# A change to a kernel

A Trainium2 kernel in Tile. Each change is traced through the code before it is run; then its result is given, and at the end why.

## The inputs

From the reference program:

~~~python
D_MODEL = 1024
BATCH = 1
SEQ = 512
DEPTH = 2
HEAD_DIM = 64
A_Q_HEADS = 8
A_KV_HEADS = 2
A_BLOCK = 128
WINDOW = 128
ROPE_THETA = 10000.0
B_HEADS = 8
GRID_W = 64
NA_MAX_KH = 8
NA_KW = 16
NA_QBLOCK_W = 16
NA_SPAN_W = 2 * NA_KW
A_Q_DIM = A_Q_HEADS * HEAD_DIM
A_KV_DIM = A_KV_HEADS * HEAD_DIM
B_DIM = B_HEADS * HEAD_DIM
ATTN_IN = A_Q_DIM + 2 * A_KV_DIM + 3 * B_DIM
ATTN_OUT = A_Q_DIM + B_DIM
SSM_D_INNER = 2 * D_MODEL
SSM_HEAD_DIM = 64
SSM_HEADS = SSM_D_INNER // SSM_HEAD_DIM
SSM_GROUPS = 8
SSM_STATE = 128
SSM_CONV = 5
SSM_CHUNK = 128
SSM_CONV_DIM = SSM_D_INNER + 2 * SSM_GROUPS * SSM_STATE
SSM_IN = SSM_D_INNER + SSM_CONV_DIM + 2 * SSM_HEADS
D_FF = 4 * D_MODEL
DN_ALPHA = (2 * DEPTH) ** 0.25
DN_BETA = (8 * DEPTH) ** -0.25
LN_EPS = 1e-5
RMS_EPS = 1e-5
NEG_INF = -1e30
N_ATTN_LAYERS = (DEPTH + 1) // 2
N_SSM_LAYERS = DEPTH // 2
kernel_name = "hybrid_window_natten_ssd_encoder"
_drawn_inputs = setup_inputs
def setup_inputs(seed: int = 0) -> dict:
    key = jax.random.key(seed)
    ks = jax.random.split(key, 20)
    f32 = jnp.float32
    nrm = lambda k, shp, sc: jax.random.normal(k, shp, f32) * sc
    dt0 = jnp.exp(jax.random.uniform(ks[9], (N_SSM_LAYERS, 2 * SSM_HEADS), f32,
                                     jnp.log(1e-3), jnp.log(1e-1)))
    return {
        "x": nrm(ks[0], (BATCH, SEQ, D_MODEL), 1.0),
        "attn_w_in": nrm(ks[1], (N_ATTN_LAYERS, D_MODEL, ATTN_IN), D_MODEL ** -0.5),
        "attn_sink": nrm(ks[2], (N_ATTN_LAYERS, A_Q_HEADS), 1.0),
        "attn_rpb": nrm(ks[3], (N_ATTN_LAYERS, B_HEADS, 2 * NA_MAX_KH - 1, 2 * NA_KW - 1), 0.1),
        "attn_w_out": nrm(ks[4], (N_ATTN_LAYERS, ATTN_OUT, D_MODEL), ATTN_OUT ** -0.5 * DN_BETA),
        "ssm_w_in": nrm(ks[5], (N_SSM_LAYERS, D_MODEL, SSM_IN), D_MODEL ** -0.5),
        "ssm_conv_w": nrm(ks[6], (N_SSM_LAYERS, SSM_CONV, SSM_CONV_DIM), SSM_CONV ** -0.5),
        "ssm_conv_b": nrm(ks[7], (N_SSM_LAYERS, SSM_CONV_DIM), 0.02),
        "ssm_dt_bias": dt0 + jnp.log(-jnp.expm1(-dt0)),
        "ssm_A_log": jnp.log(jax.random.uniform(ks[10], (N_SSM_LAYERS, 2, SSM_HEADS), f32, 1.0, 16.0)),
        "ssm_D": 1.0 + nrm(ks[11], (N_SSM_LAYERS, SSM_HEADS), 0.05),
        "ssm_norm_w": 1.0 + nrm(ks[12], (N_SSM_LAYERS, SSM_D_INNER), 0.05),
        "ssm_w_out": nrm(ks[13], (N_SSM_LAYERS, SSM_D_INNER, D_MODEL), SSM_D_INNER ** -0.5 * DN_BETA),
        "mlp_w1": nrm(ks[14], (DEPTH, D_MODEL, D_FF), D_MODEL ** -0.5),
        "mlp_w2": nrm(ks[15], (DEPTH, D_FF, D_MODEL), D_FF ** -0.5 * DN_BETA),
        "ln1_g": 1.0 + nrm(ks[16], (DEPTH, D_MODEL), 0.05),
        "ln1_b": nrm(ks[17], (DEPTH, D_MODEL), 0.02),
        "ln2_g": 1.0 + nrm(ks[18], (DEPTH, D_MODEL), 0.05),
        "ln2_b": nrm(ks[19], (DEPTH, D_MODEL), 0.02),
    }
def setup_inputs(seed=0):
    import zlib
    import numpy as np
    out = dict(_drawn_inputs(seed))
    spreads = {}
    factors = {'attn_sink': 8.0,
     'attn_rpb': 8.0,
     'ssm_conv_b': 5.224,
     'ssm_D': 6.158,
     'ssm_norm_w': 3.328}
    for name, (base, spread) in spreads.items():
        noise = np.random.default_rng([zlib.crc32(name.encode()), seed]).standard_normal(out[name].shape)
        drawn = base * np.exp(spread * noise) if base else spread * noise
        out[name] = __import__('jax').numpy.asarray(drawn.astype(out[name].dtype))
    for name, factor in factors.items():
        out[name] = (out[name] * factor).astype(out[name].dtype)
    return out
~~~

## The kernel

This version passes the check below. Parts that the changes do not touch are left out, as marked.

~~~python
from contextlib import ExitStack
import numpy as np
import concourse.bass as bass
import concourse.tile as tile
from concourse import mybir
from concourse._compat import with_exitstack
F32 = mybir.dt.float32
F32R = mybir.dt.float32r
AF = mybir.ActivationFunctionType
ALU = mybir.AluOpType
PSUM = bass.MemoryType.PSUM
DRAM = bass.MemoryType.DRAM
P = 128
T = 512
D = 1024
NT = T // P
KD = D // P
NEG = -1.0e30
ALPHA = 4.0 ** 0.25
LN_EPS = 1e-5
RMS_EPS = 1e-5
QSCALE = 0.125
G = 8
NA_START = (0, 8, 24, 32)
NA_TYPE = (0, 1, 1, 2)
NA_OFF = (16, 8, 0)
LN_EXP_SET = "natural_log_exp_and_others"
_INS = [
# ... lines 29 to 32 left out
class Weights:
    def __init__(self, nc, pool, sources, ahead):
        self.nc = nc
        self.pools = [pool]
        self.ahead = ahead
        self.sources = sources
        self.ready = []
        self.turn = 0
        self.at = 0
    def prepare(self):
# ... lines 43 to 50 left out
        raw = pool.tile([P, 1024], F32, name="w_raw")
        hi = pool.tile([P, 1024], F32R, name="w_hi")
        lo = pool.tile([P, 1024], F32R, name="w_lo")
# ... lines 54 to 57 left out
    def next(self):
        while len(self.ready) < self.ahead + 1 and self.at < len(self.sources):
            self.prepare()
        return self.ready.pop(0)
class Slots:
    def __init__(self, pool):
        self.pool = pool
    def hi(self, dtype=F32R):
        return self.pool.tile([P, T], dtype, name="hi")
    def lo(self, dtype=F32R):
        return self.pool.tile([P, T], dtype, name="lo")
@with_exitstack
def tile_encoder_trunk(ctx: ExitStack, tc: tile.TileContext, a: dict, out: bass.AP, stop=None):
    nc = tc.nc
    PE, ACT, DVE, POOL = nc.tensor, nc.scalar, nc.vector, nc.gpsimd
    const = ctx.enter_context(tc.tile_pool(name="const", bufs=1))
    slots_a = Slots(ctx.enter_context(tc.tile_pool(name="slots_a", bufs=8)))
    slots_b = Slots(ctx.enter_context(tc.tile_pool(name="slots_b", bufs=8)))
    w_pool = ctx.enter_context(tc.tile_pool(name="w", bufs=4))
    dram = ctx.enter_context(tc.tile_pool(name="scratch", bufs=1, space=DRAM))
    mmps = ctx.enter_context(tc.tile_pool(name="mmps", bufs=4, space=PSUM))
    def mm_bank():
        t = mmps.tile([P, 512], F32, name="mm")
        return t
    def banks_of(stack, counts):
        pools = {n: stack.enter_context(tc.tile_pool(name=f"ps_{n}", bufs=c, space=PSUM))
                 for n, c in counts.items()}
        def bank(name):
            return pools[name].tile([P, 512], F32, name=name)
        return bank
    def bc(ap, shape):
        return ap.broadcast_to(shape)
    sources = []
# ... lines 91 to 103 left out
    ident = const.tile([P, P], F32)
    trif = const.tile([P, P], F32)
    trib = const.tile([P, P], F32)
    half = const.tile([P, 1], F32)
    xh = [slots_a.hi() for _ in range(KD)]
    xl = [slots_a.lo() for _ in range(KD)]
    xT_view = a["xT"].rearrange("(k p) t -> k p t", p=P)
    weights.prepare()
    with tc.tile_pool(name="xload", bufs=KD) as xload:
        for k in range(KD):
            raw = xload.tile([P, T], F32, name="xraw")
# ... lines 115 to 121 left out
    ones = const.tile([P, P], F32)
    DVE.memset(ones, 1.0)
    def split3(ps, lhs_h, lhs_l, rhs_h, rhs_l, first, last):
        PE.matmul(ps, lhs_h, rhs_h, start=first, stop=False)
        PE.matmul(ps, lhs_h, rhs_l, start=False, stop=False)
        PE.matmul(ps, lhs_l, rhs_h, start=False, stop=last)
    def project(ps, chunk, xh, xl, cols=slice(0, T), m=P):
        wh = chunk[0][:, :KD * m].rearrange("p (k m) -> p k m", k=KD)
        wl = chunk[1][:, :KD * m].rearrange("p (k m) -> p k m", k=KD)
        for k in range(KD):
            split3(ps[:m, cols], wh[:, k, :], wl[:, k, :], xh[k][:, cols], xl[k][:, cols],
                   k == 0, k == KD - 1)
    def project_halves(n, xh, xl, m=P):
        chunks = [weights.next() for _ in range(n)]
        banks = [mm_bank() for _ in range(n)]
        for hf in range(2):
            for ck, ps in zip(chunks, banks):
                project(ps, ck, xh, xl, slice(hf * 256, hf * 256 + 256), m)
        return banks
    def split_out(src, hi, lo):
        ACT.activation(hi, src, AF.Copy)
        DVE.tensor_tensor(lo, src, hi.bitcast(F32), op=ALU.subtract)
    class Main:
        def __init__(self, stack, li, load_from, x_slots, h_slots):
            self.x_slots, self.h_slots = x_slots, h_slots
            self.res_pool = stack.enter_context(tc.tile_pool(name=f"res{li}", bufs=1))
            self.w2 = None
            self.tmp = stack.enter_context(tc.tile_pool(name=f"lntmp{li}", bufs=2))
            self.lnp = stack.enter_context(tc.tile_pool(name=f"lnp{li}", bufs=1))
            self.bank = banks_of(stack, {"b": 2, "t": 2})
            self.res = [self.res_pool.tile([P, D], F32, name=f"res{t}") for t in range(NT)]
            for t in range(NT):
                nc.sync.dma_start(out=self.res[t], in_=load_from[t * P:(t + 1) * P, :])
        def more_weights(self, bufs):
            self.w2_ctx = tc.tile_pool(name="w2", bufs=bufs)
            weights.pools = [w_pool, self.w2_ctx.__enter__()]
            weights.turn = 0
        def fewer_weights(self):
            weights.pools = [w_pool]
            self.w2_ctx.__exit__(None, None, None)
        def load_ln(self, row):
            self.g = self.lnp.tile([P, D], F32, name="ln_g")
            self.b = self.lnp.tile([P, D], F32, name="ln_b")
            nc.sync.dma_start(out=self.g, in_=a["ln"][2 * row:2 * row + 1, :].partition_broadcast(P))
            nc.sync.dma_start(out=self.b, in_=a["ln"][2 * row + 1:2 * row + 2, :].partition_broadcast(P))
        def sweep(self, yh, yl, scale_res, finish):
            n = len(yh)
            for hf in range(2):
# ... lines 170 to 182 left out
                for t in range(NT):
# ... lines 184 to 195 left out
                    if finish is not None:
                        if hf == 0:
                            if t == 0:
                                self.stats = [self.tmp.tile([P, 2, 6], F32, name=f"stats{i}")
# ... lines 200 to 204 left out
        def norm(self, t):
            mv = self.tmp.tile([P, 2], F32, name="mv")
            DVE.bn_aggr(mv, self.stats[t])
            ve = self.tmp.tile([P, 1], F32, name="ve")
            DVE.tensor_scalar(ve, mv[:, 1:2], LN_EPS, None, op0=ALU.add)
            rstd = self.tmp.tile([P, 1], F32, name="rstd")
            POOL.tensor_tensor(rstd, ve, half, op=ALU.pow)
            shift = self.tmp.tile([P, 1], F32, name="shift")
            DVE.scalar_tensor_tensor(shift, mv[:, 0:1], -1.0, rstd, op0=ALU.mult, op1=ALU.mult)
            for hf in range(2):
                cols = slice(hf * 512, hf * 512 + 512)
                r = self.res[t][:, cols]
                u = self.tmp.tile([P, 512], F32, name="ln_u")
# ... lines 218 to 223 left out
        def new_xT(self):
            self.xh = [self.x_slots.hi() for _ in range(KD)]
            self.xl = [self.x_slots.lo() for _ in range(KD)]
        def transpose(self, t):
            ts = slice(t * P, t * P + P)
            for kk in range(KD // 4):
                ps = self.bank("t")
                for j in range(4):
                    k = kk * 4 + j
                    PE.transpose(ps[:, j * P:j * P + P], self.res[t][:, k * P:k * P + P], ident)
                for j in range(4):
                    k = kk * 4 + j
                    ACT.activation(self.xh[k][:, ts], ps[:, j * P:j * P + P], AF.Copy)
                    DVE.tensor_tensor(self.xl[k][:, ts], ps[:, j * P:j * P + P],
                                      self.xh[k][:, ts].bitcast(F32), op=ALU.subtract)
        def mlp(self, layer, finish):
            xh, xl = self.xh, self.xl
            for q in range(4):
                hh, hl = [], []
                def act(ps):
                    r = self.tmp.tile([P, T], F32, name="relu")
                    s = self.tmp.tile([P, T], F32, name="sq")
                    h1, h2 = self.h_slots.hi(), self.h_slots.lo()
                    ACT.activation(r, ps, AF.Relu)
                    ACT.activation(h1, r, AF.Square)
                    DVE.tensor_tensor(s, r, r, op=ALU.mult)
                    DVE.tensor_tensor(h2, s, h1.bitcast(F32), op=ALU.subtract)
                    hh.append(h1)
                    hl.append(h2)
# ... lines 253 to 264 left out
    def attention(stack):
        ap = stack.enter_context(tc.tile_pool(name="att", bufs=1))
        wk = stack.enter_context(tc.tile_pool(name="attw", bufs=2))
        bank = banks_of(stack, {"o": 1, "s": 2, "t": 1})
        cos = ap.tile([P, T], F32)
        sin = ap.tile([P, T], F32)
        amask = ap.tile([P, 384], F32)
        nmask = ap.tile([P, 3, 32], F32)
        sink = ap.tile([P, 8], F32)
        nsink = ap.tile([P, 8], F32)
# ... lines 275 to 280 left out
        def rope(ps):
            sw = wk.tile([P, T], F32, name="sw", bufs=1)
            for q, s in enumerate((1, 0, 3, 2)):
                ACT.activation(sw[32 * q:32 * q + 32, :], ps[32 * s:32 * s + 32, :], AF.Copy)
            r = wk.tile([P, T], F32, name="rot", bufs=1)
            DVE.tensor_tensor(r, ps, cos, op=ALU.mult)
            POOL.tensor_tensor(sw, sw, sin, op=ALU.mult)
            DVE.tensor_tensor(r, r, sw, op=ALU.add)
            return r
        def stack_q(src):
            res = []
            for e in range(2):
                s = slice(64 * e, 64 * e + 64)
                o = slice(64 - 64 * e, 128 - 64 * e)
                st = wk.tile([P, T], F32R, name="qst", bufs=4)
                ACT.activation(st[s, :], src[s, :], AF.Copy, scale=QSCALE)
                DVE.scalar_tensor_tensor(st[o, :], src[s, :], QSCALE, st[s, :].bitcast(F32),
                                         op0=ALU.mult, op1=ALU.subtract)
                res.append(st)
            return res
        def stack_k(src, e):
            s = slice(64 * e, 64 * e + 64)
            o = slice(64 - 64 * e, 128 - 64 * e)
            kh = wk.tile([P, T], F32R, name="kh", bufs=4)
            kl = wk.tile([P, T], F32R, name="kl", bufs=4)
            ACT.activation(kh[s, :], src[s, :], AF.Copy)
            ACT.activation(kh[o, :], src[s, :], AF.Copy)
            DVE.tensor_tensor(kl[s, :], src[s, :], kh[s, :].bitcast(F32), op=ALU.subtract)
            DVE.tensor_tensor(kl[o, :], src[s, :], kh[s, :].bitcast(F32), op=ALU.subtract)
            return kh, kl
        def proj():
            ps = mm_bank()
            project(ps, weights.next(), xh, xl)
            return ps
        ops = []
        def finish_pair(o_ps):
            h1, h2 = slots_b.hi(), slots_b.lo()
            split_out(o_ps, h1, h2)
            ops.append((h1, h2))
        vb_d = dram.tile([T, 512], F32, name="vb_d")
        banks = [mm_bank() for _ in range(NT)]
# ... lines 322 to 334 left out
        vj = [ap.tile([P, 2, 512], F32, name=f"vj{j}") for j in range(4)]
# ... lines 336 to 345 left out
        vaT = wk.tile([P, T], F32, name="vaT", bufs=1)
# ... lines 347 to 350 left out
        va = ap.tile([P, NT, P], F32)
        ACT.activation(va.rearrange("p c d -> p (c d)"), v_ps, AF.Copy)
        def attend_a(pair):
# ... lines 354 to 357 left out
            for n in range(NT):
# ... lines 359 to 362 left out
                rm = wk.tile([P, 2], F32, name="rm", bufs=4)
                sm = []
                for e in range(2):
# ... lines 366 to 368 left out
                    s = wk.tile([P, 384], F32, name="s", bufs=4)
# ... lines 370 to 373 left out
                nm = wk.tile([P, 2], F32, name="nm", bufs=4)
                DVE.scalar_tensor_tensor(nm, rm, -1.0, nsink[:, hs], op0=ALU.mult, op1=ALU.min)
                es = wk.tile([P, 2], F32, name="es", bufs=4)
                DVE.tensor_tensor(es, sink[:, hs], nm, op=ALU.add)
                ACT.activation(es, es, AF.Exp)
                den = wk.tile([P, 2], F32, name="den", bufs=4)
# ... lines 380 to 382 left out
                rc = wk.tile([P, 2], F32, name="rc", bufs=4)
# ... lines 384 to 386 left out
                for e in range(2):
                    POOL.tensor_tensor(sm[e][:, :w], sm[e][:, :w], bc(rc[:, e:e + 1], [P, w]), op=ALU.mult)
                    t_ps = bank("t")
                    for i in range(len(blocks)):
                        PE.transpose(t_ps[:, i * P:i * P + P], sm[e][:, i * P:i * P + P], ident)
                    pt = wk.tile([P, 512], F32, name="pt", bufs=4)
                    ACT.activation(pt[:, :w], t_ps[:, :w], AF.Copy)
                    pts.append(pt)
                for i, b in enumerate(blocks):
                    for e in range(2):
                        PE.matmul(o_ps[64 * e:64 * e + 64, n * P:n * P + P], va[:, b, kv:kv + 64],
                                  pts[e][:, i * P:i * P + P], start=(i == 0), stop=(i == len(blocks) - 1))
            finish_pair(o_ps)
        for pair in range(4):
            attend_a(pair)
        def attend_b(pair):
# ... lines 403 to 405 left out
            qb = wk.tile([P, T], F32, name="rot", bufs=1)
# ... lines 407 to 410 left out
            for e in range(2):
                raw = wk.tile([P, 8, 48], F32, name="rpb", bufs=2)
                nc.sync.dma_start(out=raw.rearrange("p r w -> p (r w)"), in_=a["rpb"][2 * pair + e])
                row = []
                for ty in range(3):
                    bt = wk.tile([P, 8, 32], F32, name=f"bias{ty}", bufs=2)
                    POOL.tensor_tensor(bt, raw[:, :, NA_OFF[ty]:NA_OFF[ty] + 32],
                                       bc(nmask[:, ty:ty + 1, :], [P, 8, 32]), op=ALU.add)
                    row.append(bt)
                bias.append(row)
            o_ps = bank("o")
            o_v = o_ps.rearrange("p (r c) -> p r c", c=64)
            for j in range(4):
                s_ps = bank("s")
                rm = wk.tile([P, 2], F32, name="rm", bufs=4)
                nm = wk.tile([P, 2], F32, name="nm", bufs=4)
                den = wk.tile([P, 2], F32, name="den", bufs=4)
                rc = wk.tile([P, 2], F32, name="rc", bufs=4)
                s = wk.tile([P, 512], F32, name="sb", bufs=3)
                for e in range(2):
                    kh, kl = ks[e]
                    q_ap = qs[e][:, j * P:j * P + P]
                    es = slice(256 * e, 256 * e + 256)
                    for i, kk in enumerate((kh, kl)):
                        PE.matmul(s_ps[:, es], q_ap,
                                  kk.rearrange("p (r c) -> p r c", c=64)[:, :, NA_START[j]:NA_START[j] + 32],
                                  start=(i == 0), stop=(i == 1))
                    DVE.tensor_tensor_reduce(
                        s[:, es], s_ps[:, es], bias[e][NA_TYPE[j]].rearrange("p r c -> p (r c)"),
                        1.0, NEG, ALU.add, ALU.max, rm[:, e:e + 1])
                DVE.tensor_scalar(nm, rm, -1.0, None, op0=ALU.mult)
                for e in range(2):
                    es = slice(256 * e, 256 * e + 256)
                    ACT.activation(s[:, es], s[:, es], AF.Exp, bias=nm[:, e:e + 1], accum_out=den[:, e:e + 1])
                DVE.reciprocal(rc, den)
                POOL.tensor_tensor(s.rearrange("p (e k) -> p e k", e=2), s.rearrange("p (e k) -> p e k", e=2),
                                   bc(rc.unsqueeze(2), [P, 2, 256]), op=ALU.mult)
                t_ps = bank("t")
                for i in range(4):
                    PE.transpose(t_ps[:, i * P:i * P + P], s[:, i * P:i * P + P], ident)
                pt = wk.tile([P, 512], F32, name="pt", bufs=4)
                ACT.activation(pt, t_ps, AF.Copy)
                for kt in range(2):
                    for e in range(2):
                        h = 2 * pair + e
                        PE.matmul(o_v[64 * e:64 * e + 64, :, 16 * j:16 * j + 16],
                                  vj[j][:, kt, 64 * h:64 * h + 64],
                                  pt[:, 256 * e + kt * P:256 * e + kt * P + P],
                                  start=(kt == 0), stop=(kt == 1))
            finish_pair(o_ps)
        for pair in range(4):
            attend_b(pair)
        return [o[0] for o in ops], [o[1] for o in ops]
    def ssd(stack, xh, xl):
        sp = stack.enter_context(tc.tile_pool(name="ssd", bufs=1))
        wk = stack.enter_context(tc.tile_pool(name="ssdw", bufs=2))
        bank = banks_of(stack, {"y": 2, "aux": 2})
        cw = sp.tile([P, 32, 5], F32)
        cb_ = sp.tile([P, 32], F32)
        dsk = sp.tile([P, 16], F32)
        nw = sp.tile([P, 16], F32)
        dtb = sp.tile([64, 1], F32)
        alog = sp.tile([64, 1], F32)
        nc.sync.dma_start(out=cw, in_=a["conv_w"].rearrange("p (i k) -> p i k", k=5))
        nc.sync.dma_start(out=cb_, in_=a["conv_b"])
        nc.sync.dma_start(out=dsk, in_=a["d_skip"])
        nc.sync.dma_start(out=nw, in_=a["norm_w"])
        nc.sync.dma_start(out=dtb, in_=a["dt_bias"])
        nc.sync.dma_start(out=alog, in_=a["a_log"])
        reps = sp.tile([P, 1], F32)
        DVE.memset(reps, RMS_EPS)
        dt_tok = sp.tile([P, NT, 64], F32)
        ac_tok = sp.tile([P, NT, 64], F32)
        wdec = sp.tile([P, NT, 64], F32)
        cdec = sp.tile([P, 2, 2, 32], F32)
        ac_d = dram.tile([64, T], F32, name="ac_d")
        def dt_part(ps):
            def tmp(shape=(64, T)):
                t = wk.tile([P, T], F32, name="cv", bufs=10)
                return t[:shape[0], :shape[1]]
            u = tmp()
            ACT.activation(u, ps[:64, :], AF.Identity, bias=dtb)
            e = tmp()
            DVE.scalar_tensor_tensor(e, u, -1.0, u, op0=ALU.mult, op1=ALU.max)
            ACT.activation(e, e, AF.Exp, scale=-1.0)
            w = tmp()
            DVE.tensor_scalar(w, e, 1.0, None, op0=ALU.add)
            d = tmp()
            DVE.scalar_tensor_tensor(d, w, -1.0, e, op0=ALU.add, op1=ALU.subtract)
            rw = tmp()
            DVE.reciprocal(rw, w)
            DVE.tensor_tensor(d, d, rw, op=ALU.mult)
            ACT.activation(w, w, AF.Ln)
            DVE.tensor_tensor(w, w, d, op=ALU.subtract)
            dt = e
            DVE.scalar_tensor_tensor(dt, u, 0.0, w, op0=ALU.max, op1=ALU.add)
            an = sp.tile([64, 1], F32)
            ACT.activation(an, alog, AF.Exp)
            DVE.tensor_scalar(an, an, -1.0, None, op0=ALU.mult)
            at = tmp()
            DVE.tensor_scalar(at, dt, an, None, op0=ALU.mult)
            dps, aps = bank("aux"), bank("aux")
            for c in range(NT):
                PE.transpose(dps[:, c * 64:c * 64 + 64], dt[:, c * P:c * P + P], ident[:64, :64])
                PE.transpose(aps[:, c * 64:c * 64 + 64], at[:, c * P:c * P + P], ident[:64, :64])
            DVE.tensor_copy(dt_tok.rearrange("p c h -> p (c h)"), dps[:, :256])
            a_tok = tmp((P, 256)).rearrange("p (c h) -> p c h", c=NT)
            DVE.tensor_copy(a_tok.rearrange("p c h -> p (c h)"), aps[:, :256])
            cps = bank("aux")
            for c in range(NT):
                cs = slice(c * P, c * P + P)
                PE.matmul(cps[0:32, cs], a_tok[:, c, 0:32], trif, start=True, stop=True)
                PE.matmul(cps[32:64, cs], a_tok[:, c, 32:64], trib, start=True, stop=True)
            acT = tmp()
            ACT.activation(acT, cps[:64, :], AF.Copy)
            nc.sync.dma_start(out=ac_d, in_=acT)
            tps = bank("aux")
            for c in range(NT):
                PE.transpose(tps[:, c * 64:c * 64 + 64], acT[:, c * P:c * P + P], ident[:64, :64])
            DVE.tensor_copy(ac_tok.rearrange("p c h -> p (c h)"), tps[:, :256])
            ops_ = bank("aux")
            PE.matmul(ops_[:, :256], ones, a_tok.rearrange("p c h -> p (c h)"), start=True, stop=True)
            wd = wdec.rearrange("p c h -> p (c h)")
            DVE.tensor_tensor(wd, ops_[:, :256], ac_tok.rearrange("p c h -> p (c h)"), op=ALU.subtract)
            ACT.activation(wd, wd, AF.Exp)
            DVE.tensor_tensor(wd, wd, dt_tok.rearrange("p c h -> p (c h)"), op=ALU.mult)
            tot = ops_[:, :256].rearrange("p (c d h) -> p c d h", d=2, h=32)
            for s in range(2):
                ACT.activation(cdec[:, s, 0, :], tot[:, 1 + s, 0, :], AF.Exp)
                ACT.activation(cdec[:, s, 1, :], tot[:, 2 - s, 1, :], AF.Exp)
        def conv(ps, i):
            acc = wk.tile([P, T], F32, name="cv", bufs=10)
            ACT.activation(acc, ps, AF.Identity, bias=cb_[:, i:i + 1], scale=cw[:, i, 2:3])
            for k, lo_o, lo_i, n in ((0, 2, 0, T - 2), (1, 1, 0, T - 1), (3, 0, 1, T - 1), (4, 0, 2, T - 2)):
                DVE.scalar_tensor_tensor(acc[:, lo_o:lo_o + n], ps[:, lo_i:lo_i + n], cw[:, i, k:k + 1],
                                         acc[:, lo_o:lo_o + n], op0=ALU.mult, op1=ALU.add)
            ACT.activation(acc, acc, AF.Silu)
            return acc
        y_tiles = []
        def group(g, first):
            if first:
                banks = project_halves(4, xh, xl)
            else:
                banks = [None] * 4
            tiles = []
            for i, col in enumerate((16 + g, 24 + g, 2 * g, 2 * g + 1)):
                ps = banks[i]
                if ps is None:
                    ps = mm_bank()
                    project(ps, weights.next(), xh, xl)
                tiles.append(conv(ps, col))
            bt, ct, xs0, xs1 = tiles
            xs = (xs0, xs1)
            zs = []
            for i in range(2):
                ps = mm_bank()
                project(ps, weights.next(), xh, xl)
                z = wk.tile([P, T], F32, name="cv", bufs=10)
                ACT.activation(z, ps, AF.Silu)
                zs.append(z)
            cps = bank("aux")
            for c in range(NT):
                cs = slice(c * P, c * P + P)
                PE.matmul(cps[:, cs], bt[:, cs], ct[:, cs], start=True, stop=True)
            cbl = wk.tile([P, NT, P], F32, name="cbl", bufs=1)
            cbu = wk.tile([P, NT, P], F32, name="cbu", bufs=1)
            cps_v = cps.rearrange("p (c l) -> p c l", c=NT)
            DVE.tensor_tensor(cbl, cps_v, bc(trif.unsqueeze(1), [P, NT, P]), op=ALU.mult)
            DVE.tensor_tensor(cbu, cps_v, bc(trib.unsqueeze(1), [P, NT, P]), op=ALU.mult)
            def to_tok(src, name):
                ps = bank("aux")
                for c in range(NT):
                    PE.transpose(ps[:, c * P:c * P + P], src[:, c * P:c * P + P], ident)
                t = wk.tile([P, NT, P], F32, name=name, bufs=1)
                ACT.activation(t.rearrange("p c f -> p (c f)"), ps, AF.Copy)
                return t
            b_tok = to_tok(bt, "btok")
            x_tok = [to_tok(xs[j], f"xtok{j}") for j in range(2)]
            xw = {}
            for j in range(2):
                for d in range(2):
                    t = wk.tile([P, 3, 2, 64], F32, name=f"xw{j}{d}", bufs=1)
                    hd = 32 * d + 4 * g + 2 * j
                    DVE.tensor_tensor(t, x_tok[j][:, d:d + 3, :].rearrange("p c (h e) -> p c h e", h=2),
                                      bc(wdec[:, d:d + 3, hd:hd + 2].unsqueeze(3), [P, 3, 2, 64]), op=ALU.mult)
                    xw[j, d] = t
            prev = []
            for s in range(3):
                ps = bank("aux")
                for d in range(2):
                    c = s if d == 0 else 3 - s
                    for j in range(2):
                        PE.matmul(ps[:, d * 256 + j * P:d * 256 + j * P + P], b_tok[:, c, :],
                                  xw[j, d][:, c - d, :, :].rearrange("p h e -> p (h e)"),
                                  start=True, stop=True)
                pv = wk.tile([P, 2, 4, 64], F32, name=f"pv{s}", bufs=1)
                pf = pv.rearrange("p d h e -> p (d h e)")
                if s == 0:
                    ACT.activation(pf, ps, AF.Copy)
                else:
                    POOL.tensor_tensor(pv, prev[-1],
                                       bc(cdec[:, s - 1, :, 4 * g:4 * g + 4].unsqueeze(3), [P, 2, 4, 64]),
                                       op=ALU.mult)
                    DVE.tensor_tensor(pf, pf, ps, op=ALU.add)
                prev.append(pv)
            ms, css = [], []
            for h in range(4):
                hf = 4 * g + h
                r = wk.tile([P, 2, T], F32, name="r", bufs=2)
                for d in range(2):
                    nc.sync.dma_start(out=r[:, d, :],
                                      in_=ac_d[32 * d + hf:32 * d + hf + 1, :].partition_broadcast(P))
                t1 = wk.tile([P, NT, P], F32, name="t1", bufs=2)
                t2 = wk.tile([P, NT, P], F32, name="t2", bufs=2)
                full = [P, NT, P]
                POOL.tensor_tensor(t1, r[:, 0, :].rearrange("p (c l) -> p c l", c=NT),
                                   bc(ac_tok[:, :, hf:hf + 1], full), op=ALU.subtract)
                POOL.tensor_tensor(t2, r[:, 1, :].rearrange("p (c l) -> p c l", c=NT),
                                   bc(ac_tok[:, :, 32 + hf:33 + hf], full), op=ALU.subtract)
                DVE.tensor_tensor(t1, t1, t2, op=ALU.min)
                ACT.activation(t1, t1, AF.Exp)
                m = wk.tile([P, NT, P], F32, name="m", bufs=3)
                POOL.tensor_tensor(m, cbl, bc(dt_tok[:, :, hf:hf + 1], full), op=ALU.mult)
                POOL.tensor_tensor(t2, cbu, bc(dt_tok[:, :, 32 + hf:33 + hf], full), op=ALU.mult)
                DVE.tensor_tensor(m, m, t2, op=ALU.add)
                POOL.tensor_tensor(m, m, t1, op=ALU.mult)
                ms.append(m)
                cs_ = wk.tile([P, 2, 384], F32, name="cs", bufs=3)
                ACT.activation(cs_[:, 0, :], r[:, 0, P:T], AF.Exp)
                ACT.activation(cs_[:, 1, :], r[:, 1, 0:384], AF.Exp)
                POOL.tensor_tensor(cs_[:, 0, :], cs_[:, 0, :], ct[:, P:T], op=ALU.mult)
                POOL.tensor_tensor(cs_[:, 1, :], cs_[:, 1, :], ct[:, 0:384], op=ALU.mult)
                css.append(cs_)
                if h % 2 == 0:
                    continue
                j = h // 2
                yps = bank("y")
                for c in range(NT):
                    cs = slice(c * P, c * P + P)
                    for e in range(2):
                        rows = slice(64 * e, 64 * e + 64)
                        PE.matmul(yps[rows, cs], x_tok[j][:, c, 64 * e:64 * e + 64], ms[2 * j + e][:, c, :],
                                  start=True, stop=False)
                    steps = []
                    if c > 0:
                        steps.append((0, c - 1, c - 1))
                    if c < 3:
                        steps.append((1, 2 - c, c))
                    for i, (d, s, cc) in enumerate(steps):
                        for e in range(2):
                            rows = slice(64 * e, 64 * e + 64)
                            PE.matmul(yps[rows, cs], prev[s][:, d, 2 * j + e, :],
                                      css[2 * j + e][:, d, cc * P:cc * P + P],
                                      start=False, stop=(i == len(steps) - 1))
                y = slots_b.hi(F32) if g < 4 else slots_b.lo(F32)
                DVE.scalar_tensor_tensor(y, xs[j], dsk[:, 2 * g + j:2 * g + j + 1], yps,
                                         op0=ALU.mult, op1=ALU.add)
                DVE.tensor_tensor(y, y, zs[j], op=ALU.mult)
                y_tiles.append(y)
            y0, y1 = y_tiles[-2:]
            q0 = wk.tile([P, T], F32, name="q0", bufs=1)
            q1 = wk.tile([P, T], F32, name="q1", bufs=1)
            ACT.activation(q0, y0, AF.Square)
            ACT.activation(q1, y1, AF.Square)
            POOL.tensor_tensor(q0, q0, q1, op=ALU.add)
            rps = bank("y")
            PE.matmul(rps, ones, q0, start=True, stop=True)
            ACT.activation(q1, rps, AF.Ln, bias=reps, scale=1.0 / 256.0)
            ACT.activation(q1, q1, AF.Exp, scale=-0.5)
            for j, y in enumerate((y0, y1)):
                DVE.scalar_tensor_tensor(y, y, nw[:, 2 * g + j:2 * g + j + 1], q1, op0=ALU.mult, op1=ALU.mult)
        dt_ps = project_halves(1, xh, xl, 64)[0]
        dt_part(dt_ps)
        for g in range(G):
            group(g, g == 0)
        return y_tiles
    def out_rows(t):
        return out[t * P:(t + 1) * P, :]
    with ExitStack() as st:
        yh, yl = attention(st)
    x2_d = dram.tile([T, D], F32, name="x2_d")
    with ExitStack() as st:
# ... lines 693 to 696 left out
        def fin0(t):
            main.norm(t)
            main.transpose(t)
        main.sweep(yh, yl, True, fin0)
        if stop == "attn":
            for t in range(NT):
                nc.sync.dma_start(out=out_rows(t), in_=main.res[t])
            main.fewer_weights()
            return
        old = main.xh, main.xl
        def fin1(t):
            if t == 0:
                main.new_xT()
            main.norm(t)
            nc.sync.dma_start(out=x2_d[t * P:(t + 1) * P, :], in_=main.res[t])
            if stop == "mlp0":
                nc.sync.dma_start(out=out_rows(t), in_=main.res[t])
                return
            main.transpose(t)
        main.mlp(0, fin1)
        main.fewer_weights()
        if stop == "mlp0":
            return
    with ExitStack() as st:
        ys = ssd(st, main.xh, main.xl)
    with ExitStack() as st:
        main = Main(st, 1, x2_d, slots_b, slots_a)
        main.load_ln(2)
        main.more_weights(2)
        yp = tc.tile_pool(name="yh", bufs=1)
        ypool = yp.__enter__()
        yh, yl = [], []
        for i, y in enumerate(ys):
            h1 = ypool.tile([P, T], F32R, name=f"yh{i}")
            ACT.activation(h1, y, AF.Copy)
            l1 = slots_a.hi() if i < 8 else slots_a.lo()
            DVE.tensor_tensor(l1, y, h1.bitcast(F32), op=ALU.subtract)
            yh.append(h1)
            yl.append(l1)
        main.new_xT()
        def fin2(t):
            main.norm(t)
            main.transpose(t)
        main.sweep(yh, yl, True, fin2)
        yp.__exit__(None, None, None)
        if stop == "ssm":
            for t in range(NT):
                nc.sync.dma_start(out=out_rows(t), in_=main.res[t])
            main.fewer_weights()
            return
        def fin3(t):
            main.norm(t)
            nc.sync.dma_start(out=out_rows(t), in_=main.res[t])
        main.fewer_weights()
        main.more_weights(4)
        main.mlp(1, fin3)
        main.fewer_weights()
def _f1(w):
    k, n = w.shape
    return np.ascontiguousarray(
        w.reshape(k // P, P, n // P, P).transpose(2, 1, 0, 3).reshape(n // P, P, k))
def _f2(w):
    k, n = w.shape
    return np.ascontiguousarray(
        w.reshape(k // 256, 2, P, n // 512, 512).transpose(3, 0, 2, 1, 4).reshape(-1, P, 1024))
def _constants():
# ... lines 763 to 765 left out
    inv = 10000.0 ** (-(d % half) / half)
    ang = inv[:, None] * np.arange(T)[None, :]
    cos = np.cos(ang)
    sin = np.sin(ang) * np.where(d < half, -1.0, 1.0)[:, None]
    q, k = i[:, None], i[None, :]
    amask = np.concatenate([np.where(k >= q, 0.0, NEG), np.zeros((P, P)), np.where(k <= q, 0.0, NEG)], 1)
    qc = (i % 16)[:, None]
    kk = np.arange(32)[None, :]
    nm = []
    for j in (0, 1, 3):
        c = 16 * j + qc
        kc = NA_START[j] + kk
        cs = np.clip(c - 8, 0, 48)
        nm.append(np.where((kc >= cs) & (kc < cs + 16), 0.0, NEG))
    f = lambda v: np.ascontiguousarray(v, dtype=np.float32)
    return {
        "c_ident": f(np.eye(P)), "c_cos": f(cos), "c_sin": f(sin), "c_amask": f(amask),
        "c_nmask": f(np.concatenate(nm, 1)), "c_trif": f(k >= q), "c_trib": f(k <= q),
# ... lines 784 to 824 left out
def kernel(**inputs):
# ... lines 826 to 830 left out
    for name in _INS:
        arr = lay[name]
        arrays[f"in_{name}_dram"] = arr
        aps[name] = nc.dram_tensor(f"in_{name}_dram", arr.shape, mybir.dt.from_np(arr.dtype),
                                   kind="ExternalInput").ap()
    out = nc.dram_tensor("out_0_dram", (T, D), F32, kind="ExternalOutput").ap()
# ... lines 837 to 841 left out
~~~

## The check

Each version is built for the chip and then run in the instruction-level simulator with its race detector on. The run must end, and the outputs must be finite and agree with the reference within bounds. A version can fail by a data race, a semaphore race, a deadlock, NaN or inf, wrong values, a read of memory that it has not written, or a refusal by the build. The simulator fills memory that was never written with NaN and refuses most reads of bytes that still belong to an earlier tile. Tile gives a tile its slot at its first write; tiles of one tag take their slots in the order in which the code first writes them, while other ready work may be reordered; a deadlock over slots is found when the kernel is built.

## Change 1, to the kernel above

~~~diff
--- before.py
+++ after.py
@@ -485,19 +485,19 @@
         cdec = sp.tile([P, 2, 2, 32], F32)
         ac_d = dram.tile([64, T], F32, name="ac_d")
         def dt_part(ps):
-            def tmp(shape=(64, T)):
-                t = wk.tile([P, T], F32, name="cv", bufs=10)
+            def tmp(name, shape=(64, T)):
+                t = wk.tile([P, T], F32, name=name, bufs=4)
                 return t[:shape[0], :shape[1]]
-            u = tmp()
+            u = tmp("xs")
             ACT.activation(u, ps[:64, :], AF.Identity, bias=dtb)
-            e = tmp()
+            e = tmp("xs")
             DVE.scalar_tensor_tensor(e, u, -1.0, u, op0=ALU.mult, op1=ALU.max)
             ACT.activation(e, e, AF.Exp, scale=-1.0)
-            w = tmp()
+            w = tmp("z")
             DVE.tensor_scalar(w, e, 1.0, None, op0=ALU.add)
-            d = tmp()
+            d = tmp("z")
             DVE.scalar_tensor_tensor(d, w, -1.0, e, op0=ALU.add, op1=ALU.subtract)
-            rw = tmp()
+            rw = tmp("z")
             DVE.reciprocal(rw, w)
             DVE.tensor_tensor(d, d, rw, op=ALU.mult)
             ACT.activation(w, w, AF.Ln)
@@ -507,21 +507,21 @@
             an = sp.tile([64, 1], F32)
             ACT.activation(an, alog, AF.Exp)
             DVE.tensor_scalar(an, an, -1.0, None, op0=ALU.mult)
-            at = tmp()
+            at = tmp("xs")
             DVE.tensor_scalar(at, dt, an, None, op0=ALU.mult)
             dps, aps = bank("aux"), bank("aux")
             for c in range(NT):
                 PE.transpose(dps[:, c * 64:c * 64 + 64], dt[:, c * P:c * P + P], ident[:64, :64])
                 PE.transpose(aps[:, c * 64:c * 64 + 64], at[:, c * P:c * P + P], ident[:64, :64])
             DVE.tensor_copy(dt_tok.rearrange("p c h -> p (c h)"), dps[:, :256])
-            a_tok = tmp((P, 256)).rearrange("p (c h) -> p c h", c=NT)
+            a_tok = tmp("z", (P, 256)).rearrange("p (c h) -> p c h", c=NT)
             DVE.tensor_copy(a_tok.rearrange("p c h -> p (c h)"), aps[:, :256])
             cps = bank("aux")
             for c in range(NT):
                 cs = slice(c * P, c * P + P)
                 PE.matmul(cps[0:32, cs], a_tok[:, c, 0:32], trif, start=True, stop=True)
                 PE.matmul(cps[32:64, cs], a_tok[:, c, 32:64], trib, start=True, stop=True)
-            acT = tmp()
+            acT = tmp("xs")
             ACT.activation(acT, cps[:64, :], AF.Copy)
             nc.sync.dma_start(out=ac_d, in_=acT)
             tps = bank("aux")
@@ -538,36 +538,65 @@
             for s in range(2):
                 ACT.activation(cdec[:, s, 0, :], tot[:, 1 + s, 0, :], AF.Exp)
                 ACT.activation(cdec[:, s, 1, :], tot[:, 2 - s, 1, :], AF.Exp)
-        def conv(ps, i):
-            acc = wk.tile([P, T], F32, name="cv", bufs=10)
+        def conv(ps, i, name, bufs):
+            acc = wk.tile([P, T], F32, name=name, bufs=bufs)
             ACT.activation(acc, ps, AF.Identity, bias=cb_[:, i:i + 1], scale=cw[:, i, 2:3])
             for k, lo_o, lo_i, n in ((0, 2, 0, T - 2), (1, 1, 0, T - 1), (3, 0, 1, T - 1), (4, 0, 2, T - 2)):
                 DVE.scalar_tensor_tensor(acc[:, lo_o:lo_o + n], ps[:, lo_i:lo_i + n], cw[:, i, k:k + 1],
                                          acc[:, lo_o:lo_o + n], op0=ALU.mult, op1=ALU.add)
             ACT.activation(acc, acc, AF.Silu)
             return acc
+        full = [P, NT, P]
         y_tiles = []
-        def group(g, first):
-            if first:
-                banks = project_halves(4, xh, xl)
-            else:
-                banks = [None] * 4
+        def inputs(g):
+            banks = project_halves(4, xh, xl) if g == 0 else [None] * 4
             tiles = []
-            for i, col in enumerate((16 + g, 24 + g, 2 * g, 2 * g + 1)):
+            for i, (col, name, bufs) in enumerate(((16 + g, "bt", 2), (24 + g, "ct", 2),
+                                                   (2 * g, "xs", 4), (2 * g + 1, "xs", 4))):
                 ps = banks[i]
                 if ps is None:
                     ps = mm_bank()
                     project(ps, weights.next(), xh, xl)
-                tiles.append(conv(ps, col))
-            bt, ct, xs0, xs1 = tiles
-            xs = (xs0, xs1)
-            zs = []
+                tiles.append(conv(ps, col, name, bufs))
             for i in range(2):
                 ps = mm_bank()
                 project(ps, weights.next(), xh, xl)
-                z = wk.tile([P, T], F32, name="cv", bufs=10)
+                z = wk.tile([P, T], F32, name="z", bufs=4)
                 ACT.activation(z, ps, AF.Silu)
-                zs.append(z)
+                tiles.append(z)
+            return tiles
+        def decays(g):
+            es, rs = [], []
+            for h in range(4):
+                hf = 4 * g + h
+                r = wk.tile([P, 2, T], F32, name="r", bufs=2)
+                for d in range(2):
+                    nc.sync.dma_start(out=r[:, d, :],
+                                      in_=ac_d[32 * d + hf:32 * d + hf + 1, :].partition_broadcast(P))
+                e = wk.tile([P, NT, P], F32, name="e", bufs=5)
+                t = wk.tile([P, NT, P], F32, name="tb", bufs=2)
+                POOL.tensor_tensor(e, r[:, 0, :].rearrange("p (c l) -> p c l", c=NT),
+                                   bc(ac_tok[:, :, hf:hf + 1], full), op=ALU.subtract)
+                POOL.tensor_tensor(t, r[:, 1, :].rearrange("p (c l) -> p c l", c=NT),
+                                   bc(ac_tok[:, :, 32 + hf:33 + hf], full), op=ALU.subtract)
+                DVE.tensor_tensor(e, e, t, op=ALU.min)
+                ACT.activation(e, e, AF.Exp)
+                es.append(e)
+            for j in range(2):
+                r2 = wk.tile([P, 2, 384], F32, name="r2", bufs=2)
+                for d in range(2):
+                    for q in range(2):
+                        row = 32 * d + 4 * g + 2 * j + q
+                        c0 = P - P * d
+                        nc.sync.dma_start(out=r2[64 * q:64 * q + 64, d, :],
+                                          in_=ac_d[row:row + 1, c0:c0 + 384].partition_broadcast(64))
+                ACT.activation(r2, r2, AF.Exp)
+                rs.append(r2)
+            return es, rs
+        def mix(g, tiles, dec):
+            bt, ct, xs0, xs1, z0, z1 = tiles
+            xs, zs = (xs0, xs1), (z0, z1)
+            es, rs = dec
             cps = bank("aux")
             for c in range(NT):
                 cs = slice(c * P, c * P + P)
@@ -575,8 +604,8 @@
             cbl = wk.tile([P, NT, P], F32, name="cbl", bufs=1)
             cbu = wk.tile([P, NT, P], F32, name="cbu", bufs=1)
             cps_v = cps.rearrange("p (c l) -> p c l", c=NT)
-            DVE.tensor_tensor(cbl, cps_v, bc(trif.unsqueeze(1), [P, NT, P]), op=ALU.mult)
-            DVE.tensor_tensor(cbu, cps_v, bc(trib.unsqueeze(1), [P, NT, P]), op=ALU.mult)
+            DVE.tensor_tensor(cbl, cps_v, bc(trif.unsqueeze(1), full), op=ALU.mult)
+            DVE.tensor_tensor(cbu, cps_v, bc(trib.unsqueeze(1), full), op=ALU.mult)
             def to_tok(src, name):
                 ps = bank("aux")
                 for c in range(NT):
@@ -584,8 +613,8 @@
                 t = wk.tile([P, NT, P], F32, name=name, bufs=1)
                 ACT.activation(t.rearrange("p c f -> p (c f)"), ps, AF.Copy)
                 return t
+            x_tok = [to_tok(xs[j], f"xtok{j}") for j in range(2)]
             b_tok = to_tok(bt, "btok")
-            x_tok = [to_tok(xs[j], f"xtok{j}") for j in range(2)]
             xw = {}
             for j in range(2):
                 for d in range(2):
@@ -613,76 +642,61 @@
                                        op=ALU.mult)
                     DVE.tensor_tensor(pf, pf, ps, op=ALU.add)
                 prev.append(pv)
-            ms, css = [], []
-            for h in range(4):
-                hf = 4 * g + h
-                r = wk.tile([P, 2, T], F32, name="r", bufs=2)
+            ys = []
+            for j in range(2):
+                ms = []
+                for h in (2 * j, 2 * j + 1):
+                    hf = 4 * g + h
+                    m = wk.tile([P, NT, P], F32, name="m", bufs=3)
+                    t = wk.tile([P, NT, P], F32, name="tu", bufs=2)
+                    POOL.tensor_tensor(m, cbl, bc(dt_tok[:, :, hf:hf + 1], full), op=ALU.mult)
+                    POOL.tensor_tensor(t, cbu, bc(dt_tok[:, :, 32 + hf:33 + hf], full), op=ALU.mult)
+                    DVE.tensor_tensor(m, m, t, op=ALU.add)
+                    POOL.tensor_tensor(m, m, es[h], op=ALU.mult)
+                    ms.append(m)
                 for d in range(2):
-                    nc.sync.dma_start(out=r[:, d, :],
-                                      in_=ac_d[32 * d + hf:32 * d + hf + 1, :].partition_broadcast(P))
-                t1 = wk.tile([P, NT, P], F32, name="t1", bufs=2)
-                t2 = wk.tile([P, NT, P], F32, name="t2", bufs=2)
-                full = [P, NT, P]
-                POOL.tensor_tensor(t1, r[:, 0, :].rearrange("p (c l) -> p c l", c=NT),
-                                   bc(ac_tok[:, :, hf:hf + 1], full), op=ALU.subtract)
-                POOL.tensor_tensor(t2, r[:, 1, :].rearrange("p (c l) -> p c l", c=NT),
-                                   bc(ac_tok[:, :, 32 + hf:33 + hf], full), op=ALU.subtract)
-                DVE.tensor_tensor(t1, t1, t2, op=ALU.min)
-                ACT.activation(t1, t1, AF.Exp)
-                m = wk.tile([P, NT, P], F32, name="m", bufs=3)
-                POOL.tensor_tensor(m, cbl, bc(dt_tok[:, :, hf:hf + 1], full), op=ALU.mult)
-                POOL.tensor_tensor(t2, cbu, bc(dt_tok[:, :, 32 + hf:33 + hf], full), op=ALU.mult)
-                DVE.tensor_tensor(m, m, t2, op=ALU.add)
-                POOL.tensor_tensor(m, m, t1, op=ALU.mult)
-                ms.append(m)
-                cs_ = wk.tile([P, 2, 384], F32, name="cs", bufs=3)
-                ACT.activation(cs_[:, 0, :], r[:, 0, P:T], AF.Exp)
-                ACT.activation(cs_[:, 1, :], r[:, 1, 0:384], AF.Exp)
-                POOL.tensor_tensor(cs_[:, 0, :], cs_[:, 0, :], ct[:, P:T], op=ALU.mult)
-                POOL.tensor_tensor(cs_[:, 1, :], cs_[:, 1, :], ct[:, 0:384], op=ALU.mult)
-                css.append(cs_)
-                if h % 2 == 0:
-                    continue
-                j = h // 2
+                    ops_ = bank("y")
+                    for i in range(3):
+                        c = i + 1 - d
+                        s = c - 1 if d == 0 else 2 - c
+                        PE.matmul(ops_[:, i * P:i * P + P],
+                                  prev[s][:, d, 2 * j:2 * j + 2, :].rearrange("p h e -> p (h e)"),
+                                  ct[:, c * P:c * P + P], start=True, stop=True)
+                    DVE.tensor_tensor(rs[j][:, d, :], ops_[:, :384], rs[j][:, d, :], op=ALU.mult)
                 yps = bank("y")
                 for c in range(NT):
                     cs = slice(c * P, c * P + P)
                     for e in range(2):
-                        rows = slice(64 * e, 64 * e + 64)
-                        PE.matmul(yps[rows, cs], x_tok[j][:, c, 64 * e:64 * e + 64], ms[2 * j + e][:, c, :],
-                                  start=True, stop=False)
-                    steps = []
-                    if c > 0:
-                        steps.append((0, c - 1, c - 1))
-                    if c < 3:
-                        steps.append((1, 2 - c, c))
-                    for i, (d, s, cc) in enumerate(steps):
-                        for e in range(2):
-                            rows = slice(64 * e, 64 * e + 64)
-                            PE.matmul(yps[rows, cs], prev[s][:, d, 2 * j + e, :],
-                                      css[2 * j + e][:, d, cc * P:cc * P + P],
-                                      start=False, stop=(i == len(steps) - 1))
+                        PE.matmul(yps[64 * e:64 * e + 64, cs], x_tok[j][:, c, 64 * e:64 * e + 64],
+                                  ms[e][:, c, :], start=True, stop=True)
                 y = slots_b.hi(F32) if g < 4 else slots_b.lo(F32)
                 DVE.scalar_tensor_tensor(y, xs[j], dsk[:, 2 * g + j:2 * g + j + 1], yps,
                                          op0=ALU.mult, op1=ALU.add)
+                POOL.tensor_tensor(y[:, P:], y[:, P:], rs[j][:, 0, :], op=ALU.add)
+                POOL.tensor_tensor(y[:, :384], y[:, :384], rs[j][:, 1, :], op=ALU.add)
                 DVE.tensor_tensor(y, y, zs[j], op=ALU.mult)
-                y_tiles.append(y)
-            y0, y1 = y_tiles[-2:]
+                ys.append(y)
             q0 = wk.tile([P, T], F32, name="q0", bufs=1)
             q1 = wk.tile([P, T], F32, name="q1", bufs=1)
-            ACT.activation(q0, y0, AF.Square)
-            ACT.activation(q1, y1, AF.Square)
+            ACT.activation(q0, ys[0], AF.Square)
+            ACT.activation(q1, ys[1], AF.Square)
             POOL.tensor_tensor(q0, q0, q1, op=ALU.add)
             rps = bank("y")
             PE.matmul(rps, ones, q0, start=True, stop=True)
             ACT.activation(q1, rps, AF.Ln, bias=reps, scale=1.0 / 256.0)
             ACT.activation(q1, q1, AF.Exp, scale=-0.5)
-            for j, y in enumerate((y0, y1)):
+            for j, y in enumerate(ys):
                 DVE.scalar_tensor_tensor(y, y, nw[:, 2 * g + j:2 * g + j + 1], q1, op0=ALU.mult, op1=ALU.mult)
+            y_tiles.extend(ys)
         dt_ps = project_halves(1, xh, xl, 64)[0]
         dt_part(dt_ps)
+        tiles = inputs(0)
+        dec = decays(0)
         for g in range(G):
-            group(g, g == 0)
+            mix(g, tiles, dec)
+            if g + 1 < G:
+                dec = decays(g + 1)
+                tiles = inputs(g + 1)
         return y_tiles
     def out_rows(t):
         return out[t * P:(t + 1) * P, :]
~~~

### Trace

1. The diff, hunk by hunk.
 - `dt_part`: `tmp` takes a tag. The one "cv" tag (bufs 10) becomes "xs" and "z" with bufs 4. "xs" holds u, e, at, acT; "z" holds w, d, rw, a_tok.
 - `conv`: takes a tag and bufs.
 - `group` is split into `inputs` (tags bt 2, ct 2, xs 4, z 4), `decays` (r 2, e 5, tb 2, r2 2) and `mix`.
 - `to_tok`: the x transposes move ahead of the b transposes; bank "aux" is unchanged.
 - The inter-chunk term: `css` and its accumulating matmuls give way to `ops_` in bank "y", scaled by `rs[j]`, then added to y on POOL.
 - Driver: `inputs(0)`, `decays(0)`, then per g: `mix(g)`, `decays(g+1)`, `inputs(g+1)`.

2. Does any `dt_part` temporary lose its slot too soon? First writes in "xs" are u, e, at, acT, which fill four slots. The fifth, xs0 of group 0, needs u released. The last read of u is `DVE.scalar_tensor_tensor(dt, u, 0.0, w, ...)`. xs1 needs e, which is also `dt`; its last readers are `PE.transpose(dps...)` and `tensor_scalar(at, dt, ...)`. Group 1 takes the slots of at and acT, last read by transposes and by the DMA to `ac_d`. In "z", w, d, rw and a_tok come first; z0 waits on rw and z1 on d. Every awaited reader stands earlier in the code and needs nothing from the waiter.

3. Weight order. `weights.next()` pops in order: previously dt, then per group four conv chunks and two z chunks. `inputs(g)` draws 4 then 2, with `project_halves(4, xh, xl)` for g == 0 as before. `mix` and `decays` draw none, so the sequence is the same.

4. Slots in the group loop. For g = 0, e takes slots 0 to 3. In `decays(1)` the first e takes slot 4, and the second waits for es[0] of group 0, last read by `POOL.tensor_tensor(m, m, es[h], ...)` in `mix(0)`, which is written before `decays(1)`. A middle trip, g = 4, has the same shape. The last trip, g = 7, calls `mix(7)` and allocates no more inputs. r2 (2 slots, 2 per group) waits on the POOL adds of the preceding mix. bt and ct use one slot per group of two; xs and z two of four. For m with 3 slots, the fourth m of a mix waits on ms[0] of j = 0, last read by the `yps` matmuls of j = 0, also earlier. No wait points forward in the code.

5. PSUM counts: mm 4, y 2, aux 2, eight banks in all. Within `mix`, "y" goes ops_ (d=0), ops_ (d=1), yps, again for j = 1, then rps. yps of j = 0 waits for the DVE multiply that reads the first ops_; that multiply needs `rs[j]`, made in `decays`. The second bank is freed the same way. In "aux", the first cps is read by cbl and cbu, then come three to_tok banks and three state banks, each evacuated before the second next one is needed. Swapping x and b alters only which bank each gets.

6. Are the accumulate bits safe in `ops_`? Three matmuls write columns 0, 128 and 256, each `start=True, stop=True`. The Trainium skill's page "PSUM — Partial Sum Buffer" says that such a first matmul clears the bits of the whole bank on its quadrants, but not the data. Nothing later accumulates there, so finished columns keep their sums. `yps` was two-step accumulation and is now one matmul per rows × columns, so the same argument covers it. The read stops at `ops_[:, :384]`, exactly what was written.

7. Indices of the inter-chunk term. The old steps were d = 0: state s = c - 1 for c = 1..3; d = 1: state 2 - c for c = 0..2. The new code, d = 0, i = 0: c = 1, s = 0; i = 2: c = 3, s = 2. For d = 1, i = 0: c = 0, s = 2; i = 2: c = 2, s = 0. These match. The lhsT `prev[s][:, d, 2*j:2*j+2, :]` is [128 states, 128], rhs is 128 tokens of ct, and the output is [128, 128] with head 2j on partitions 0–63 and 2j+1 on 64–127.

8. Does the decay land on the same rows and tokens? `row = 32 * d + 4 * g + 2 * j + q` fills partitions 64q to 64q+63, so q is the head half. `c0 = P - P * d` gives 128 for d = 0 and 0 for d = 1, which are the old slices `P:T` and `0:384`. For g = 7, j = 1, q = 1, d = 1 the row is 63, the last of `ac_d`. The factor exp(ac) depends on head and token, not on state, so it moves out of the state sum exactly in algebra. The adds go to `y[:, P:]` and `y[:, :384]`, both 384 wide.

9. Unwritten bytes? r2 gets four DMAs, (d, q) over all pairs: 2 × 64 partitions and both 384-wide halves. `ACT.activation(r2, r2, AF.Exp)` reads just that. `ac_d` is wholly written in `dt_part` before `decays(0)`, and Tile's access tracking orders each reader after it. r is written for d = 0 and 1. y is written whole by DVE before the POOL adds, and the z multiply then reads it on DVE after a cross-engine dependency.

10. Operand legality. `DVE.tensor_tensor(rs..., ops_[:, :384], rs..., ...)` has one PSUM input and one SBUF input. The POOL adds use y and rs, both SBUF. The in-place operands overlap exactly with the same pattern. All start at partition 0, so no DVE quadrant mismatch arises. Column offsets are multiples of 4 bytes.

11. Space, in bytes per partition, small tiles taken as 32. Old tags changed: 20480 + 8192 + 8192 + 6144 + 9216 = 52224. New: bt, ct, xs, z 24576; r 8192; e 10240; tb 4096; r2 6144; tu 4096; m 6144; sum 63488. Kept tags: cbl/cbu 4096, token tiles 6144, xw 6144, pv 6144, q 4096, giving 90112 for "ssdw". "ssd" is 640+128+64+64+3072+512 plus 128 for four small ones, 4608. Outside: slots 65536, weights 3 × 4096 × 4 = 49152, const about 2080. The total is 211488.
 The SBUF page gives about 208 KiB usable, 212992, so about 1.5 KiB stays free. Hidden const tiles could matter, so a comparison helps: the second `Main` adds res 16384, yh 32768, w2 24576, ln 8192, and in lntmp at least ln_u, relu and sq 12288 plus about 768 of small tiles. That is 94976, against 94720 here. If lntmp is reserved as one pool, the passing code already needs slightly more. The exact padding is not printed, so a small doubt remains.

12. Remaining names. `full` is defined before its closures run; `y_tiles.extend(ys)` keeps the order (g, j), and `slots_b` is still filled as hi for g < 4 and lo after. `dec` and `tiles` for g+1 replace the old ones after `mix(g)`. The left-out parts of `prepare`, `sweep` and `norm` are untouched.

13. Weighing. No order, index or coverage fault was found. The riskiest new access is the in-place scaling of r2 by `ops_`, closed by the row and column arithmetic in steps 7 and 8. The residual risk is the SBUF total, which fits narrowly. The forecast is that the version passes.

Verdict before the run: it passes the check (chance of passing: 86 in 100).

### Result

The version passed the check.

## Why change 1 passed

A near version deadlocked:

~~~text
DeadlockException: Deadlock detected!
Tile xs_5285 (needed by I-5286, InstReciprocal from kernel.py::501) is waiting for a slot of tag 'xs' (without tag= or offset=, a tile's tag is its name) of pool 'ssdw' (bufs=4); all of that tag's slots are held by xs_5276, xs_5278, xs_5281, xs_5283.
Tile mm_6042 (needed by I-6049, InstMatmult from kernel.py::125) is waiting for a slot of tag 'mm' (without tag= or offset=, a tile's tag is its name) of pool 'mmps' (bufs=4); all of that tag's slots are held by mm_5362, mm_5363, mm_5966, mm_6004.
[cut]
~~~

From that version to this one:

~~~diff
--- before.py
+++ after.py
@@ -486,17 +486,17 @@
         ac_d = dram.tile([64, T], F32, name="ac_d")
         def dt_part(ps):
-            def tmp(shape=(64, T)):
-                t = wk.tile([P, T], F32, name="xs", bufs=4)
+            def tmp(name, shape=(64, T)):
+                t = wk.tile([P, T], F32, name=name, bufs=4)
                 return t[:shape[0], :shape[1]]
-            u = tmp()
+            u = tmp("xs")
             ACT.activation(u, ps[:64, :], AF.Identity, bias=dtb)
-            e = tmp()
+            e = tmp("xs")
             DVE.scalar_tensor_tensor(e, u, -1.0, u, op0=ALU.mult, op1=ALU.max)
             ACT.activation(e, e, AF.Exp, scale=-1.0)
-            w = tmp()
+            w = tmp("z")
             DVE.tensor_scalar(w, e, 1.0, None, op0=ALU.add)
-            d = tmp()
+            d = tmp("z")
             DVE.scalar_tensor_tensor(d, w, -1.0, e, op0=ALU.add, op1=ALU.subtract)
-            rw = tmp()
+            rw = tmp("z")
             DVE.reciprocal(rw, w)
             DVE.tensor_tensor(d, d, rw, op=ALU.mult)
@@ -508,5 +508,5 @@
             ACT.activation(an, alog, AF.Exp)
             DVE.tensor_scalar(an, an, -1.0, None, op0=ALU.mult)
-            at = tmp()
+            at = tmp("xs")
             DVE.tensor_scalar(at, dt, an, None, op0=ALU.mult)
             dps, aps = bank("aux"), bank("aux")
@@ -515,5 +515,5 @@
                 PE.transpose(aps[:, c * 64:c * 64 + 64], at[:, c * P:c * P + P], ident[:64, :64])
             DVE.tensor_copy(dt_tok.rearrange("p c h -> p (c h)"), dps[:, :256])
-            a_tok = tmp((P, 256)).rearrange("p (c h) -> p c h", c=NT)
+            a_tok = tmp("z", (P, 256)).rearrange("p (c h) -> p c h", c=NT)
             DVE.tensor_copy(a_tok.rearrange("p c h -> p (c h)"), aps[:, :256])
             cps = bank("aux")
@@ -522,5 +522,5 @@
                 PE.matmul(cps[0:32, cs], a_tok[:, c, 0:32], trif, start=True, stop=True)
                 PE.matmul(cps[32:64, cs], a_tok[:, c, 32:64], trib, start=True, stop=True)
-            acT = tmp()
+            acT = tmp("xs")
             ACT.activation(acT, cps[:64, :], AF.Copy)
             nc.sync.dma_start(out=ac_d, in_=acT)
~~~

The tightest place is `dt_part`. Between `DVE.scalar_tensor_tensor(d, w, -1.0, e, ...)` and `scalar_tensor_tensor(dt, u, 0.0, w, ...)`, u, e, w and d are all still needed, and `rw` needs a fifth buffer there. The near version named every temporary "xs" with bufs=4.

Its message fits exactly: `xs_5285`, needed by the `InstReciprocal`, finds the slots held by `xs_5276`, `xs_5278`, `xs_5281` and `xs_5283`, which in writing order are u, e, w, d. All four have readers after the reciprocal that need its result, directly or through `d` and `w`, so none can be freed first. The "mm" wait is likely a consequence; the message is cut.

Here `u` and `e = tmp("xs")` use one tag, and `w`, `d`, `rw = tmp("z")` another. "xs" gets u, e, at, acT; "z" gets w, d, rw, a_tok: four each, so none waits inside `dt_part`. The fifth of each tag, xs0 and z0, waits on u and rw, whose last readers, the `dt` line and the multiply of d by rw, are written earlier and independent of the waiter. Before the change, "cv" had ten slots for eight temporaries.

The deciding rule, that a tile takes its slot at first write and holds it until its readers finish, comes from the stated check and the message. The near version's deadlock is found at build, so nothing reaches a chip.

The trace in hindsight. The forecast was right. Step 2 decided it: it listed both tags' first four writers and showed that the fifth of each waits only on readers written earlier.

Step 6 is false in "`yps` was two-step accumulation": the old chain had two matmuls at c = 0 and 3, but three at c = 1 and 2 (one start plus two `steps`). Its conclusion stands, because the new matmuls each start and stop alone.

Step 11 recounts to 211488, leaving about 1,300 bytes. Its comparison rested on a guess about how `lntmp` is reserved; the pass settles that the space fits in the build. Step 13 named the r2 scaling as riskiest, while the near version broke in the `dt_part` slots.

To carry over. When temporaries move from a deep tag to a shallower one, count, when each new one is first written, how many earlier ones are read by that very instruction or still have reads or writes that depend on it, directly or through others; the new tag needs a slot for every one of these plus the newcomer, or the code must change, for example by splitting the temporaries between tags.
